# A change to a kernel

A Trainium2 kernel in raw Bass. Each change is traced through the code before it is run; then its result is given, and at the end why.

## The inputs

From the reference program:

~~~python
D_MODEL = 1024
BATCH = 1
SEQ = 256
DEPTH = 1
GDN_HEAD_K = 128
GDN_HEAD_V = 128
GDN_HEADS = D_MODEL // GDN_HEAD_V
GDN_CONV = 4
GDN_CHUNK = 64
GDN_QK_DIM = GDN_HEADS * GDN_HEAD_K
GDN_V_DIM = GDN_HEADS * GDN_HEAD_V
GDN_CONV_DIM = 2 * GDN_QK_DIM + GDN_V_DIM
ATT_HEAD_DIM = 128
ATT_HEADS = D_MODEL // ATT_HEAD_DIM
ATT_KV_HEADS = 2
ATT_Q_DIM = ATT_HEADS * ATT_HEAD_DIM
ATT_KV_DIM = ATT_KV_HEADS * ATT_HEAD_DIM
IDX_HEADS = 8
IDX_DIM = 64
TOPK_MAX = 256
Q_BLOCK = 128
ROPE_THETA = 500000.0
ROPE_FRACTION = 4
D_FF = 4 * D_MODEL
EPS = 1e-6
IN_SPLITS = (GDN_CONV_DIM, GDN_V_DIM, GDN_HEADS, GDN_HEADS,
             ATT_Q_DIM, ATT_KV_DIM, ATT_KV_DIM,
             IDX_HEADS * IDX_DIM, IDX_DIM, IDX_HEADS,
             D_MODEL, D_MODEL)
IN_PROJ_DIM = (GDN_CONV_DIM + GDN_V_DIM + 2 * GDN_HEADS + ATT_Q_DIM + 2 * ATT_KV_DIM
               + IDX_HEADS * IDX_DIM + IDX_DIM + IDX_HEADS + 2 * D_MODEL)
CHUNK = 64
HEAD_DIM = 64
N_RET_HEADS = 8
def setup_inputs(seed=0):
    out = dict(first_inputs(seed))
    for name, value in second_inputs(seed + 1).items():
        if name != "x":
            out[name + "_2"] = value
    return out
def setup_inputs(seed=0):
    import zlib
    import numpy as np
    out = dict(_drawn_inputs(seed))
    spreads = {}
    factors = {'gdn_norm_g': 7.23,
     'q_norm_g': 8.0,
     'k_norm_g': 8.0,
     'norm_mlp_g': 2.917,
     'g_mix_2': 4.637,
     'g_ret_out_2': 8.0,
     'g_fox_q_2': 8.0,
     'g_fox_k_2': 8.0,
     'g_xattn_2': 8.0,
     'g_mem_2': 8.0,
     'g_xq_2': 8.0,
     'g_xk_2': 8.0,
     'g_ffn_2': 15.438}
    for name, (base, spread) in spreads.items():
        noise = np.random.default_rng([zlib.crc32(name.encode()), seed]).standard_normal(out[name].shape)
        drawn = base * np.exp(spread * noise) if base else spread * noise
        out[name] = __import__('jax').numpy.asarray(drawn.astype(out[name].dtype))
    for name, factor in factors.items():
        out[name] = (out[name] * factor).astype(out[name].dtype)
    return out
~~~

## The kernel

This version passes the check below. Parts that the changes do not touch are left out, as marked.

~~~python
from contextlib import ExitStack
import concourse.bass as bass
from concourse import mybir
F32 = mybir.dt.float32
F32R = mybir.dt.float32r
ALU = mybir.AluOpType
ACT = mybir.ActivationFunctionType
AX_X = mybir.AxisListType.X
P = 128
SEQ = 256
NT = SEQ // P
D = 1024
KT = D // P
EPS = 1e-6
NCOL = 512
CK = 4
SLOTS = 4
DFF = 4096
# ... lines 19 to 29 left out
C_ID, C_ONES, C_CUM, C_ZERO, C_TRI, C_TRIX, C_NEG, C_LEV = 0, 128, 256, 384, 512, 640, 768, 896
# ... lines 31 to 68 left out
def retention_weights():
    import numpy as np
    w = np.zeros((P, 8 * 384), np.float32)
    s, t = np.arange(SEQ)[:, None], np.arange(SEQ)[None, :]
# ... lines 73 to 79 left out
def build(nc, x_in, norm_mix_g, w_in, conv_w, a_log, dt_bias, gdn_norm_g, q_norm_g, k_norm_g, w_out,
# ... lines 81 to 84 left out
    with ctx:
        def sb(name, shape, dt=F32, stack=None):
            return (stack or ctx).enter_context(nc.sbuf_tensor(name, shape, dt))
        named = {}
        def sem(name):
            if name not in named:
                named[name] = ctx.enter_context(nc.semaphore(name))
            return named[name]
        blocks = []
        def segment(name, w, first, widths, kt=KT):
            start = len(blocks)
            for width in widths:
                chunk0 = blocks[-1]["chunk0"] + blocks[-1]["chunks"] if blocks else 0
                blocks.append(dict(seg=name, w=w, col=first, n=width, kt=kt, chunk0=chunk0, chunks=-(-kt // CK)))
                first += width
# ... lines 100 to 106 left out
        B_O = segment("out", w_out[0], 0, [512] * 2)
        B_UP = segment("up", w_mlp_up[0], 0, [512] * 8)
        B_DN = segment("down", w_mlp_down[0], 0, [512] * 2, kt=DFF // P)
# ... lines 110 to 113 left out
        B_XO = segment("xo", w_xo_2[0], 0, [512] * 2)
        B_GU = len(blocks)
        for c in range(0, DFF2, 512):
            n = min(512, DFF2 - c)
            segment("gate2", w_gate_2[0], c, [n])
            segment("up2", w_up_2[0], c, [n])
        B_D2 = segment("down2", w_down_2[0], 0, [512] * 2, kt=DFF2 // P)
        B_END = len(blocks)
        EARLY = [B_O + 1, B_DN + 1, B_O2 + 1, B_XO + 1, B_D2 + 1]
        V_QG, V_KG, V_GN, V_DT, V_AL, V_BF, V_FQ, V_FK, V_XQ, V_XK, V_RO = 0, 128, 256, 384, 392, 400, 408, 472, 536, 792, 1048
        V_N = V_RO + NCOL
        with nc.sbuf_tensor("raw", [P, SLOTS, CK, NCOL], F32) as raw:
# ... lines 126 to 133 stand in the diff
        cw = sb("cw", [P, 4, 24])
        vec = sb("vec", [P, V_N])
        sm = sb("sm", [P, 640])
        ident = cst[:, C_ID:C_ID + P]
# ... lines 138 to 143 stand in the diff
        def root(name):
            return ROOTS.index(name) + 1
        MIXER = 24800
        a1 = ExitStack()
        ar = sb("mix1", [P, MIXER], F32, a1)
        a1.close()
# ... lines 150 to 156 stand in the diff
        a3.close()
        a4 = ExitStack()
        h2_hi = sb("h2_hi", [P, DFF2 // P, SEQ], F32R, a4)
        h2_lo = sb("h2_lo", [P, DFF2 // P, SEQ], F32R, a4)
        hid2 = sb("hid2", [P, NT, NCOL], F32, a4)
        sg2 = sb("sg2", [P, 2, NT, NCOL], F32, a4)
        a4.close()
        def view(base, at, *shape):
            n = 1
            for s in shape:
                n *= s
            v = base[:, at:at + n]
# ... lines 169 to 179 left out
        ZG = view(ar, 10416, NT, D)
        OA = view(ar, 12464, NT, 8, 128)
        TMP = view(ar, 14512, 2, NCOL)
        YT = view(ar, 15536, 24, SEQ)
# ... lines 184 to 186 left out
        qT = view(ar, 15536, 8, SEQ)
        kT = view(ar, 17584, 2, SEQ)
        iqT = view(ar, 18096, 4, SEQ)
        ikT = view(ar, 19120, SEQ)
        IKD = view(ar, 19376, NT, 2, 64)
        SC = view(ar, 19632, NT, SEQ)
        BIAS = view(ar, 20144, NT, SEQ)
        RT = view(ar, 20656, 4, NT * 160)
        RTI = view(ar, 21936, 4, NT * 72)
        RL = view(ar, 22512, 8, SEQ)
# ... lines 197 to 218 left out
        def st(at, n):
            return sm[:, at:at + n]
        SS, RS = st(0, 12), st(12, 12)
        HRS, QRS = st(24, 2), st(26, 2)
        SSA, RNA = st(28, 20), st(48, 20)
        IWS = st(68, 16)
        MX8 = st(84, 16)
        NEGM, SUMS, RSUM = st(100, 32), st(132, 32), st(164, 32)
        GA_, BT = st(196, 16), st(212, 16)
        SP = st(228, 48)
        GC = st(276, 32)
        EG, ED = st(340, 16), st(356, 16)
        KDF, BRK = st(372, 8), st(404, 16)
        RNE, VRK = st(308, 16), st(324, 16)
        SSK, RQK = st(420, 32), st(452, 32)
        SSO, RSO = st(484, 16), st(500, 16)
        FSQ, FQ = SP[:, 0:16], SP[:, 16:32]
        MHALF = st(540, 64)
        FL = st(608, 16).rearrange("p (t h) -> p t h", t=2)
        SSF, RNF = SSK, RQK
# ... lines 239 to 245 stand in the diff
        MG2 = view(ar2, 10256, NT, D)
        MEM = view(ar2, 12304, NT, D)
        T0 = 14352
        RT2 = view(ar2, T0, 4, NT * 512)
        rqT = view(ar2, T0, 4, SEQ)
        rkT = view(ar2, T0 + 1024, 4, SEQ)
        PT2 = view(ar2, T0 + 2048, 3072)
        RSQ = view(ar2, T0 + 1024, NT, NCOL)
        TG = view(ar2, 23632, NT, NCOL)
        SQR = view(ar2, 21584, NT, 16, 64)
        QA = view(ar2, 19472, NT, 8, 66)
        KA = view(ar2, 20528, NT, 8, 66)
        qaT = view(ar2, T0, 8, SEQ)
        kaT = view(ar2, T0 + 2048, 8, SEQ)
# ... lines 260 to 265 left out
        xqT = view(ar2, T0, 8, SEQ)
        xkT = view(ar2, T0 + 2048, 8, SEQ)
# ... lines 268 to 277 left out
        def at(base, step, i):
            return base if i is None else base + step * i
        def chunk_shape(b, c):
            return min(CK, blocks[b]["kt"] - CK * c), blocks[b]["n"]
        BY_POOL = {(b, 1) for b in (B_Q + 4, B_Q + 5)} | {(b, c) for b in range(B_GB + 1, B_Z + 2) for c in range(2)} | {(B_D2, 1)}
        assert all(c < blocks[b]["chunks"] for b, c in BY_POOL)
        def block_columns(b):
            first = blocks[b]["col"] - (A0 if blocks[b]["seg"] == "a" else 2048)
            return slice(first, first + blocks[b]["n"])
        def pool_chunk(b, c):
            return (b, c) in BY_POOL
        def low_parts(b, c):
            mine = pool_chunk(b, c)
            return sum(pool_chunk(e, d) == mine for e in range(b + 1) for d in range(blocks[e]["chunks"]) if (e, d) <= (b, c))
# ... lines 292 to 295 left out
        def half_bank(bank, lv):
            return bank[:, 0:SEQ].rearrange("p (a m h) -> p a m h", a=4, h=1 << lv)
# ... lines 298 to 300 left out
        def _(sp):
            def load(b, c, i=None):
# ... lines 303 to 305 left out
                if n >= SLOTS:
                    sp.wait_ge(sem("mm_done"), at(n - SLOTS + 1, 4, i))
# ... lines 308 to 325 left out
            for q in range(4):
                c, j = divmod(q, 2)
                cols = slice(SEQ * q, SEQ * q + SEQ)
                sp.dma_start(x[:, :, cols], x_in[0].rearrange("(t p) d -> p t d", p=P)[:, :, cols]).then_inc(sem(f"x_in{q}"), 16)
                src = blocks[0]["w"][2 * P * q:2 * P * q + 2 * P, blocks[0]["col"]:blocks[0]["col"] + NCOL]
                sp.dma_start(raw[:, c, 2 * j:2 * j + 2, :], src.rearrange("(k p) n -> p k n", p=P))\
                    .then_inc(sem(f"loaded{c}" if j else f"first{c}"), 16)
            b = 0
            while b < B_END:
                pairs = 0
                while (b >= 2 and b + 2 * pairs + 1 < B_END
                       and all(blocks[b + 2 * pairs + j]["seg"] == blocks[b]["seg"] and blocks[b + 2 * pairs + j]["n"] == NCOL
                               and blocks[b + 2 * pairs + j]["chunks"] == 2 for j in range(2))):
                    pairs += 1
                if pairs >= 2:
                    with sp.Fori(0, pairs) as i:
# ... lines 342 to 345 left out
                else:
                    for c in range(0 if b else 2, blocks[b]["chunks"]):
# ... lines 348 to 356 left out
        def _(pe):
            act_w = (s_hi, s_lo)
            def mm(b, i=None, stat=act_w, turned=None, hidden=None, quarters=None):
                blk = blocks[b]
                pairs = range(blk["kt"] // 2) if quarters is None else quarters
                if b >= 2 and pairs[0] == 0:
                    pe.wait_ge(sem("ev0"), at(b - 1, 2, i))
                    pe.wait_ge(sem("ev1"), at(b - 1, 2, i))
                for pair in pairs:
                    c = 2 * pair // CK
                    n = blk["chunk0"] + c
                    kn, width = chunk_shape(b, c)
                    if b == 0:
                        pe.wait_ge(sem("split_lo" if pair % 2 else "first_lo"), c + 1)
                    elif 2 * pair == CK * c:
                        pe.wait_ge(sem("split_lo_pool" if pool_chunk(b, c) else "split_lo"), at(low_parts(b, c), 4, i))
# ... lines 373 to 379 stand in the diff
                        o = G[b % 2][t][:, 0:width]
                        hi, lo = (s[:, kt, P * t:P * t + P] for s in stat)
                        wh, wl = (s[:, n % SLOTS, kt - CK * c, 0:width] for s in (w_hi, w_lo))
                        nc.tensor.matmul(o, hi, wh, start=kt == 0, stop=False)
                        nc.tensor.matmul(o, hi, wl, start=False, stop=False)
                        last = nc.tensor.matmul(o, lo, wh, start=False, stop=kt == blk["kt"] - 1)
                        if early and t == 0 and kt == blk["kt"] - 1:
                            last.then_inc(sem("first_tile"), 1)
                    if kt == CK * c + kn - 1:
                        last.then_inc(sem("mm_done"), 1)
            def turn(src, waits, banks=range(4)):
                for q in banks:
                    for s, v in waits(q):
                        pe.wait_ge(sem(s), v)
                    for kk in range(2):
                        for t in range(NT):
                            last = nc.tensor.transpose(M[q][:, (2 * kk + t) * P:(2 * kk + t + 1) * P], src(2 * q + kk, t), ident)
                    last.then_inc(sem("turn_pe"), 1)
            def xtile(kt, t):
                return x[:, t, P * kt:P * kt + P]
            def spin(n):
                for _ in range(n):
                    nc.tensor.matmul(G[1][0][:, :], idle[:, 0:P], idle[:, P:P + NCOL], start=True, stop=True)
# ... lines 403 to 405 left out
            nc.tensor.transpose(M[0][:, 0:8], hidden_rows[0:8, :], ident[0:8, 0:8]).then_inc(sem("vec_pe"), 1)
            turn(xtile, lambda q: [(f"x_in{q}", 16), ("vec_dve", 1)], banks=range(2))
            spin(2)
            mm(B_A, turned=4, quarters=[0])
            turn(xtile, lambda q: [(f"x_in{q}", 16)], banks=range(2, 4))
            mm(B_A, turned=4, quarters=[1, 2, 3])
            for k in range(1, 5):
                mm(B_A + k)
                if k == 3:
                    pe.wait_ge(sem("rows_in"), 16 * 6)
                    nc.tensor.transpose(M[0][:, 0:48], hidden_rows[0:48, :], ident[0:48, 0:48])
                    nc.tensor.transpose(M[0][:, 128:224], conv_rows[0:96, :], ident[0:96, 0:96]).then_inc(sem("vec_pe"), 1)
            mm(B_Q)
            def operands(banks):
                for e in banks:
                    if e >= 3:
                        pe.wait_ge(sem("relu"), 6)
# ... lines 423 to 425 left out
                    for j in range(1 if e == 2 else 2):
                        for t in range(NT):
# ... lines 428 to 432 left out
                            last = nc.tensor.transpose(o[:, (2 * j + t) * P:(2 * j + t + 1) * P], src, ident)
# ... lines 434 to 438 left out
            for t in range(NT):
                for par in (0, 1) if t == 0 else (1, 0):
                    for q in range(4):
                        bank = par if t == 0 else 2 * par + q // 2
                        if t == 1 and par == 0 and q % 2 == 0:
                            pe.wait_ge(sem("relu"), 2)
# ... lines 445 to 458 left out
            def attention(work, queries, keys, values, width, exps, exps_turned):
# ... lines 460 to 473 left out
                def turned(k):
# ... lines 475 to 503 left out
            pe.wait_ge(sem("relu"), 6)
# ... lines 505 to 510 left out
            pe.wait_ge(sem("ev0"), B_Q + 6)
            pe.wait_ge(sem("ev1"), B_Q + 6)
# ... lines 513 to 579 left out
            for k, lv in enumerate(LEVELS):
# ... lines 581 to 592 left out
                if lv != LEVELS[-1]:
                    if k == 0:
                        pe.wait_ge(sem("base_even"), 8 * NB)
                    for u in range(4):
                        pe.wait_ge(sem("inv_xt"), 4 * k + u + 1)
                        for q in range(4):
                            last = nc.tensor.transpose(M[u][:, P * q:P * q + P], XT[:, 4 * u + q, :], ident)
# ... lines 600 to 612 left out
            mm(B_GA + 1, quarters=[1])
# ... lines 614 to 637 left out
                    last = nc.tensor.matmul(M[half][:, P * q:P * q + P], YT[:, h, P:2 * P], ST[:, h, :], start=True, stop=True)
                last.then_inc(sem("o_pe"), 1)
            for half in range(2):
                pe.wait_ge(sem("st_v"), half + 1)
                for q in range(4):
                    h = 4 * half + q
                    last = nc.tensor.matmul(M[2 + half][:, P * q:P * q + P], QK[:, 8 + h, :], UV[:, 1, h, :], start=True, stop=True)
                last.then_inc(sem("o_pe"), 1)
            mm(B_GA + 1, quarters=[2, 3])
            for half in range(2):
                turn(lambda kt, t: O1[:, t, kt, :], lambda q: [("o_done", 1 + q // 2)], banks=range(2 * half, 2 * half + 2))
# ... lines 649 to 681 stand in the diff
            for e in range(4):
                for j in range(2):
                    for t in range(NT):
                        c = (RQ if e < 2 else RK) + P * (2 * (e % 2) + j)
                        last = nc.tensor.transpose(M[e][:, (2 * j + t) * P:(2 * j + t + 1) * P], P2R[:, t, c:c + P], ident)
                last.then_inc(sem("retT"), 1)
            mm(B_2 + 4)
            mm(B_2 + 5)
            pe.wait_ge(sem("ret_act"), 2)
            pe.wait_ge(sem("ret_dve"), 2)
# ... lines 692 to 720 left out
            turn(lambda kt, t: MEM[:, t, P * kt:P * kt + P], lambda q: [("ret_oc", q - 1)] if q >= 2 else [])
            mm(B_KV, turned=20)
            mm(B_KV + 1, quarters=[0])
# ... lines 724 to 727 left out
            mm(B_KV + 1, quarters=[1, 2, 3])
# ... lines 729 to 751 left out
            turn(xtile, lambda q: [("ev0", B_O2 + 1 + q // 2), ("ev1", B_O2 + 1 + q // 2), ("turn_lo", 24)])
            def cross_operands(banks):
                for e in banks:
                    if e >= 4:
                        pe.wait_ge(sem("xT_act" if e % 2 == 0 else "xT_dve"), (e - 4) // 2 + 1)
                        pe.wait_ge(sem("ev0"), B_XQ + 1 + (e - 4) // 2)
                        pe.wait_ge(sem("ev1"), B_XQ + 1 + (e - 4) // 2)
# ... lines 759 to 783 left out
            turn(xtile, lambda q: [("ev0", B_XO + 1 + q // 2), ("ev1", B_XO + 1 + q // 2), ("turn_lo", 32)])
            def hidden2(p, i=None, q_n=2):
                pe.wait_ge(sem("hid2_sq"), at(p + 1, 1, i))
                for q in range(q_n):
                    if p >= 1 or i is not None:
                        pe.wait_ge(sem("hid2_lo"), at(2 * (p - 1) + q + 1, 2, i))
# ... lines 790 to 811 left out
        def _(act):
# ... lines 813 to 818 left out
            def split(b, c, i=None):
                n = blocks[b]["chunk0"] + c
                kn, width = chunk_shape(b, c)
                act.wait_ge(sem(f"loaded{n % SLOTS}"), at(16 * (n // SLOTS + 1), 16, i))
                nc.scalar.activation(w_hi[:, n % SLOTS, 0:kn, 0:width], raw[:, n % SLOTS, 0:kn, 0:width], ACT.Copy)\
                    .then_inc(sem("split_hi"), 1)
            def begin(b, i=None):
                for c in range(2, blocks[b]["chunks"]):
                    split(b, c, i)
                if b + 1 < B_END:
                    for c in range(2):
                        split(b + 1, c, i)
            def mm_finished(b, i=None):
                act.wait_ge(sem("mm_done"), at(blocks[b]["chunk0"] + blocks[b]["chunks"], 4, i))
            def project(b, dst, scale, i=None):
                mm_finished(b, i)
                nc.scalar.activation(dst, G[b % 2][0][:, 0:blocks[b]["n"]], ACT.Copy, scale=scale).then_inc(sem("ev0"), 1)
# ... lines 836 to 851 left out
            act.dma_start(ident, consts[:, C_ID:C_ID + P]).then_inc(sem("ident_in"), 16)
            act.dma_start(hidden_rows[0:8, :], norm_mix_g[0].rearrange("(k p) -> k p", p=P)).then_inc(sem("ident_in"), 16)
            for q in range(4):
                c, j = divmod(q, 2)
                act.wait_ge(sem(f"loaded{c}" if j else f"first{c}"), 16)
# ... lines 857 to 872 left out
            act.wait_ge(sem("ev1"), 5)
            act.wait_ge(sem("ev0"), 5)
# ... lines 875 to 897 left out
            nc.scalar.activation(RL[:, 0:8:2, 0:P], M[0].rearrange("p (a b) -> p a b", a=4), ACT.Relu).then_inc(sem("relu"), 1)
            act.wait_ge(sem("scores"), 2)
            nc.scalar.activation(RL[:, 1:8:2, 0:P], M[1].rearrange("p (a b) -> p a b", a=4), ACT.Relu).then_inc(sem("relu"), 1)
            begin(B_Q + 2)
            act.wait_ge(sem("acc"), 1)
            for n, (bank, h0) in enumerate(((2, 1), (3, 5), (0, 0), (1, 4))):
                act.wait_ge(sem("scores"), 3 + n)
                nc.scalar.activation(RL[:, h0:h0 + 3:2, :], M[bank].rearrange("p (a b) -> p a b", a=2), ACT.Relu).then_inc(sem("relu"), 1)
# ... lines 906 to 941 left out
            def taken_back(e):
# ... lines 943 to 945 left out
                bank = M[3]
# ... lines 947 to 955 left out
            for e in range(13):
# ... lines 957 to 964 left out
                if e >= 1:
                    act.wait_ge(sem("conv_dve"), e)
                    bank = M[(e - 1) % 3].rearrange("p (a b) -> p a b", a=2)
                    nc.scalar.activation(bank, YT[:, 2 * e - 2:2 * e, :], ACT.Tanh, scale=0.5).then_inc(sem("conv_tanh"), 1)
                if e in (4, 8):
                    b = B_GB + (e == 8)
                    for t in range(NT):
                        gate(b, G[b % 2][t][:, :], t, HRS[:, t:t + 1]).then_inc(sem("gb_tanh"), 1)
# ... lines 973 to 987 left out
            for u in range(4):
                act.wait_ge(sem("gdn_kq"), u + 1)
                for q in range(4):
                    n = 4 * u + q
                    ins = nc.scalar.activation(QK[:, n, :], M[(u + 2) % 4][:, P * q:P * q + P], ACT.Copy, scale=RQK[:, 16 + n:17 + n])
# ... lines 993 to 999 left out
            for k, lv in enumerate(LEVELS):
                for u in range(4):
# ... lines 1002 to 1004 left out
                    nc.scalar.activation(blocks_of(PS[:, 4 * u:4 * u + 4, :], lv, 0), half_bank(M[u], lv), ACT.Copy).then_inc(sem("inv_pc"), 1)
                if lv != LEVELS[-1]:
                    for u in range(4):
# ... lines 1008 to 1011 left out
                        nc.scalar.activation(old, new, ACT.Copy).then_inc(sem("inv_x"), 1)
                        if lv == 4 and u < 2:
                            gate(B_GA, TMP[:, u], u, HRS[:, u:u + 1], []).then_inc(sem(f"ev{u}"), 1)
            for half in range(2):
# ... lines 1016 to 1018 left out
                nc.scalar.activation(WT[:, 4 * half:4 * half + 4, :], M[half].rearrange("p (a b) -> p a b", a=4), ACT.Copy, scale=-1.0).then_inc(sem("gdn_wc"), 1)
            for half in range(2):
                act.wait_ge(sem("st_kv"), half + 1)
                nc.scalar.activation(ST[:, 4 * half:4 * half + 4, :], M[2 + half].rearrange("p (a b) -> p a b", a=4), ACT.Copy).then_inc(sem("st_new"), 1)
            def output_squares(t):
                for h in range(8):
                    ins = nc.scalar.activation(junk[:, P * h:P * h + P], O1[:, t, h, :], ACT.Square, accum_out=SSO[:, 8 * t + h:8 * t + h + 1])
                ins.then_inc(sem("o_sq"), 1)
            for half in range(2):
                act.wait_ge(sem("o_pe"), half + 1)
                sig(nc.scalar.activation(O1[:, 0, 4 * half:4 * half + 4, :], M[half].rearrange("p (a b) -> p a b", a=4), ACT.Copy), "o_copied")
            own("o_copied")
            act.wait_ge(sem("back_act"), 8)
            output_squares(0)
            act.wait_ge(sem("o_sq"), 1)
            act.wait_ge(sem("o_raw"), 2)
            output_squares(1)
            for t in range(NT):
                gate(B_GA + 1, TMP[:, t], t, HRS[:, t:t + 1], [("gate_used", 1)]).then_inc(sem(f"ev{t}"), 1)
            act.wait_ge(sem("o_sq"), 2)
            turn_hi()
            begin(B_O)
            begin(B_O + 1)
            turn_hi(NORMS["mlp"])
# ... lines 1043 to 1068 stand in the diff
            turn_hi(NORMS["mix2"])
            act.wait_ge(sem("ev0"), B_2)
            act.wait_ge(sem("ev1"), B_2)
            act.dma_start(WR, ret_w).then_inc(sem("ret_w_in"), 16)
            act.dma_start(MEM, mem_2[0].rearrange("(t p) d -> p t d", p=P)).then_inc(sem("mem_in"), 16)
            squares(2, x)
            act.wait_ge(sem("root"), root("mix2"))
            rs2 = RS[:, 4:5]
            for k in range(4):
                begin(B_2 + k)
                project(B_2 + k, P2R[:, 0, NCOL * k:NCOL * k + NCOL], rs2)
            begin(B_2 + 4)
            for e, dst in ((0, rqT[:, 0:2, :]), (2, rkT[:, 0:2, :])):
                act.wait_ge(sem("retT"), e + 1)
                nc.scalar.activation(dst, M[e].rearrange("p (a b) -> p a b", a=2), ACT.Copy).then_inc(sem("ret_act"), 1)
# ... lines 1084 to 1087 left out
            act.wait_ge(sem("ev0"), B_2 + 6)
            act.wait_ge(sem("ev1"), B_2 + 6)
            for t in range(NT):
                ins = nc.scalar.activation(SQR[:, t], P2F[:, t, 0:1024].rearrange("p (h d) -> p h d", d=64), ACT.Square)
# ... lines 1092 to 1095 left out
            for t in range(NT):
                act.wait_ge(sem("ret_o"), t + 1)
                nc.scalar.activation(MG2[:, t, 0:NCOL], M[2 + t][:, :], ACT.Copy).then_inc(sem("ret_oc"), 1)
# ... lines 1099 to 1102 left out
            act.wait_ge(sem("ev0"), B_2 + 4)
            act.wait_ge(sem("ev1"), B_2 + 4)
            nc.scalar.activation(TG, P2R[:, :, RG:RG + NCOL], ACT.Tanh, scale=0.5).then_inc(sem("rg_tanh"), 1)
            act.wait_ge(sem("ret_cen"), 1)
            nc.scalar.activation(RSQ, MG2[:, :, 0:NCOL], ACT.Square).then_inc(sem("ret_sq"), 1)
# ... lines 1108 to 1112 left out
            rs4 = RS[:, 6:7]
# ... lines 1114 to 1116 left out
            for e in range(0, 8, 2):
                act.wait_ge(sem("foxT_pe"), e + 1)
                dst = (qaT if e < 4 else kaT)[0:66, 2 * (e % 4):2 * (e % 4) + 2, :]
                nc.scalar.activation(dst, M[e % 4][0:66, :].rearrange("p (a b) -> p a b", a=2), ACT.Copy).then_inc(sem("foxT_act"), 1)
# ... lines 1121 to 1131 left out
            act.wait_ge(sem("ev0"), B_O2)
            act.wait_ge(sem("ev1"), B_O2)
            nc.scalar.activation(SQX, KV[:, :, 0:D], ACT.Square).then_inc(sem("x_sqk"), 1)
            begin(B_O2 + 1)
            turn_hi(NORMS["xattn"])
            act.wait_ge(sem("ev0"), B_XQ)
            act.wait_ge(sem("ev1"), B_XQ)
            squares(4, x)
            act.wait_ge(sem("root"), root("xattn"))
            for k in range(2):
                begin(B_XQ + k)
                project(B_XQ + k, XQ[:, 0, NCOL * k:NCOL * k + NCOL], RS[:, 8:9])
                act.wait_ge(sem("ev0"), B_XQ + k + 1)
                act.wait_ge(sem("ev1"), B_XQ + k + 1)
# ... lines 1146 to 1154 left out
                for e in (4 * k, 4 * k + 2):
                    act.wait_ge(sem("xT_pe"), e + 1)
                    dst = (xkT if e < 4 else xqT)[:, 2 * (e % 4):2 * (e % 4) + 2, :]
                    nc.scalar.activation(dst, M[e % 4].rearrange("p (a b) -> p a b", a=2), ACT.Copy).then_inc(sem("xT_act"), 1)
# ... lines 1159 to 1165 left out
            act.wait_ge(sem("ev0"), B_GU)
            act.wait_ge(sem("ev1"), B_GU)
            squares(5, x)
            act.wait_ge(sem("root"), root("ffn"))
            def gate_tanh(p, i=None):
# ... lines 1171 to 1173 left out
                for t in range(NT):
                    if i is not None or p > 0:
                        act.wait_ge(sem(f"ev{t}"), at(b - 1, 2, i))
                    nc.scalar.activation(sg2[:, 0, t, 0:n], G[b % 2][t][:, 0:n], ACT.Tanh, scale=RS5H[:, t:t + 1]).then_inc(sem("gate_tanh"), 1)
            def scale_hidden(p, i=None):
                n = blocks[B_GU + 2 * p]["n"]
                for t in range(NT):
                    act.wait_ge(sem(f"ev{t}"), at(B_GU + 2 * p + 2, 2, i))
                    ins = nc.scalar.activation(hid2[:, t, 0:n], hid2[:, t, 0:n], ACT.Copy, scale=RS5Q[:, t:t + 1])
                ins.then_inc(sem("hid2_sq"), 1)
            def hidden2_hi(p, i=None, q_n=2):
                for q in range(q_n):
                    act.wait_ge(sem("hid2_pe"), at(2 * p + q + 1, 2, i))
# ... lines 1187 to 1213 left out
        def _(dve):
# ... lines 1215 to 1219 left out
            def link(ins):
                sig(ins, "dve_step")
                dve.wait_ge(sem("dve_step"), seen["dve_step"])
            def split(b, c, i=None):
# ... lines 1224 to 1227 left out
                dve.wait_ge(sem("split_hi"), at(n + 1, 4, i))
                s = n % SLOTS
                V.tensor_tensor(w_lo[:, s, 0:kn, 0:width], raw[:, s, 0:kn, 0:width], w_hi[:, s, 0:kn, 0:width].bitcast(F32), ALU.subtract)\
                    .then_inc(sem("split_lo"), 1)
            def begin(b, i=None):
                for c in range(2, blocks[b]["chunks"]):
                    split(b, c, i)
                if b + 1 < B_END:
                    for c in range(2):
                        split(b + 1, c, i)
            def mm_finished(b, i=None):
                dve.wait_ge(sem("mm_done"), at(blocks[b]["chunk0"] + blocks[b]["chunks"], 4, i))
            def project(b, dst, scale, i=None):
                mm_finished(b, i)
                V.tensor_scalar(dst, G[b % 2][1][:, 0:blocks[b]["n"]], scale, None, ALU.mult).then_inc(sem("ev1"), 1)
            def residual(b, half, last=False):
                for t in range(NT):
                    if b in EARLY and t == 0:
                        dve.wait_ge(sem("first_tile"), EARLY.index(b) + 1)
                    else:
                        mm_finished(b)
                    cols = x[:, t, NCOL * half:NCOL * half + NCOL]
                    ins = V.tensor_tensor(cols, G[b % 2][t][:, :], cols, ALU.add)
                    ins.then_inc(sem("x_final") if last else sem(f"ev{t}"), 1)
            def turn_lo(norm=None, banks=range(4)):
                for q in banks:
                    dve.wait_ge(sem("turn_hi"), seen.get("turn_lo", 0) + 1)
# ... lines 1255 to 1257 left out
                    else:
                        for kk in range(2):
                            kt = 2 * q + kk
# ... lines 1261 to 1263 left out
            def mean_squares(norm):
                dve.wait_ge(sem("stat_ss"), 2 * norm + 2)
                V.tensor_scalar(RS[:, 2 * norm:2 * norm + 2], SS[:, 2 * norm:2 * norm + 2], 1 / D, EPS, ALU.mult, ALU.add).then_inc(sem("root_asked"), 1)
# ... lines 1267 to 1276 left out
            for q in range(4):
# ... lines 1278 to 1281 left out
                V.tensor_tensor(w_lo[:, c, k, :], raw[:, c, k, :], w_hi[:, c, k, :].bitcast(F32), ALU.subtract)\
                    .then_inc(sem("split_lo" if j else "first_lo"), 1)
# ... lines 1284 to 1298 left out
            dve.wait_ge(sem("ev0"), 5)
            dve.wait_ge(sem("ev1"), 5)
# ... lines 1301 to 1309 left out
            V.tensor_scalar(SSA, SSA, 1 / P, EPS, ALU.mult, ALU.add).then_inc(sem("root_asked"), 1)
# ... lines 1311 to 1326 left out
            for t in range(NT):
                ns = P * (t + 1)
                dve.wait_ge(sem("relu"), 2 if t == 0 else 6)
# ... lines 1330 to 1371 left out
            def attention(work, scale, width, mask, lm, pts, dst):
# ... lines 1373 to 1391 left out
                def turned(k):
# ... lines 1393 to 1425 left out
            def z_block(b, half):
                for t in range(NT):
                    dve.wait_ge(sem("z_tanh"), 2 * half + t + 1)
                    cols = ZG[:, t, NCOL * half:NCOL * half + NCOL]
                    V.scalar_tensor_tensor(cols, cols, 1.0, G[b % 2][t][:, :], ALU.add, ALU.mult).then_inc(sem(f"ev{t}"), 1)
# ... lines 1431 to 1441 left out
            for e in range(16):
# ... lines 1443 to 1458 left out
                if e in (5, 9):
                    b = B_GB + (e == 9)
                    cols = slice(NCOL * (e == 9), NCOL * (e == 9) + NCOL)
                    for t in range(NT):
                        dve.wait_ge(sem("gb_tanh"), 2 * (b - B_GB) + t + 1)
                        V.scalar_tensor_tensor(oa[:, t, cols], G[b % 2][t][:, :], 1.0, oa[:, t, cols], ALU.add, ALU.mult).then_inc(sem(f"ev{t}"), 1)
                if e == 12:
                    z_block(B_Z, 0)
                    dve.wait_ge(sem("back_act"), 8)
                    V.tensor_scalar(SSK, SSK, 0.25, EPS, ALU.mult, ALU.add).then_inc(sem("root_asked"), 1)
# ... lines 1469 to 1479 left out
            def decayed(dst, u, factors, name):
                bank = M[(u + 2) % 4]
# ... lines 1482 to 1508 left out
            def gate_a(b, half):
                cols = slice(NCOL * half, NCOL * half + NCOL)
                for t in range(NT):
                    dve.wait_ge(sem(f"ev{t}"), b + 1)
                    ins = V.scalar_tensor_tensor(ZG[:, t, cols], TMP[:, t], 1.0, ZG[:, t, cols], ALU.add, ALU.mult)
                sig(ins, "gate_used")
            for k, lv in enumerate(LEVELS):
# ... lines 1516 to 1521 left out
                if k == 0:
                    for t in range(NT):
                        dve.wait_ge(sem(f"ev{t}"), B_Z + 2)
# ... lines 1525 to 1537 left out
            def output_norm(t):
# ... lines 1539 to 1541 left out
                V.tensor_scalar(SSO[:, c], SSO[:, c], EPS, None, ALU.add).then_inc(sem("root_asked"), 1)
# ... lines 1543 to 1556 left out
            for half in range(2):
                hh = slice(4 * half, 4 * half + 4)
                dve.wait_ge(sem("o_pe"), 5 + half)
                sig(V.tensor_tensor(O1[:, 1, hh, :], M[2 + half].rearrange("p (a b) -> p a b", a=4), O1[:, 1, hh, :], ALU.add), "o_raw")
# ... lines 1561 to 1566 left out
            cols, o = halves[0]
            sig(V.scalar_tensor_tensor(o, oa[:, :, cols], 0.5, o, ALU.mult, ALU.add), "o_done")
            cols, o = halves[1]
            for t in range(NT):
                dve.wait_ge(sem(f"ev{t}"), B_GA + 2)
                link(V.scalar_tensor_tensor(o[:, t], TMP[:, t], 1.0, o[:, t], ALU.add, ALU.mult))
                ins = V.scalar_tensor_tensor(o[:, t], oa[:, t, cols], 0.5, o[:, t], ALU.mult, ALU.add)
                if t == 0:
                    turn_lo(banks=range(2))
            sig(ins, "o_done")
            turn_lo(banks=range(2, 4))
            begin(B_O)
            residual(B_O, 0)
            begin(B_O + 1)
            residual(B_O + 1, 1)
# ... lines 1582 to 1619 stand in the diff
            rs2 = RS[:, 5:6]
            for k in range(4):
                begin(B_2 + k)
                project(B_2 + k, P2R[:, 1, NCOL * k:NCOL * k + NCOL], rs2)
                if k == 1:
                    dve.wait_ge(sem("ev0"), B_2 + 2)
                    dve.wait_ge(sem("ev1"), B_2 + 2)
                    qk = P2R[:, :, 0:1024].rearrange("p t (h d) -> p t h d", d=64)
                    cr, sr = (spread(cst[:, C_ROPE_R + 64 * n:C_ROPE_R + 64 * n + 64].rearrange("p (t d) -> p t d", t=2), 2, 16) for n in range(2))
                    pr = [RT2[:, n].rearrange("p (t h d) -> p t h d", t=2, h=16) for n in range(4)]
                    sig(rotate(qk[:, :, :, 0:32], qk[:, :, :, 32:64], cr, sr, pr, V, link), "ret_rot")
# ... lines 1631 to 1647 left out
            link(V.tensor_reduce(SSF, SQR.rearrange("p t h d -> p (t h) d"), AX_X, ALU.add))
            V.tensor_scalar(SSF, SSF, 1 / 64, EPS, ALU.mult, ALU.add).then_inc(sem("root_asked"), 1)
# ... lines 1650 to 1653 left out
            for t in range(NT):
                dve.wait_ge(sem("ret_oc"), t + 1)
                ins = V.tensor_reduce(MU[:, 8 * t:8 * t + 8], ret[t], AX_X, ALU.add)
            link(ins)
            turn_lo(NORMS["mem"])
# ... lines 1659 to 1661 left out
            for t in range(NT):
                ins = V.tensor_tensor(ret[t], ret[t], spread(MU[:, 8 * t:8 * t + 8], 2, 64), ALU.subtract)
            ins.then_inc(sem("ret_cen"), 1)
            dve.wait_ge(sem("ev0"), B_2 + 8)
            dve.wait_ge(sem("ev1"), B_2 + 8)
            link(V.tensor_tensor(sp2, P2F[:, :, 1536:1544], spread(vec[:, V_BF:V_BF + 8], 1, 2), ALU.add))
# ... lines 1668 to 1670 left out
            link(V.tensor_reduce(VAR, RSQ.rearrange("p t (h d) -> p (t h) d", d=64), AX_X, ALU.add))
            V.tensor_scalar(VAR, VAR, 1 / 64, EPS, ALU.mult, ALU.add).then_inc(sem("root_asked"), 1)
            dve.wait_ge(sem("f_ln"), 1)
            V.tensor_tensor(FL.rearrange("p t h -> p (t h)"), FL.rearrange("p t h -> p (t h)"), SP[:, 16:32], ALU.subtract).then_inc(sem("fox_f"), 1)
# ... lines 1675 to 1729 left out
            V.tensor_scalar(SSX, SSX, 1 / 256, EPS, ALU.mult, ALU.add).then_inc(sem("root_asked"), 1)
# ... lines 1731 to 1745 left out
            for k in range(2):
                begin(B_XQ + k)
                project(B_XQ + k, XQ[:, 1, NCOL * k:NCOL * k + NCOL], RS[:, 9:10])
                for e in (4 * k + 1, 4 * k + 3):
# ... lines 1750 to 1752 left out
                    if e == 5:
                        dve.wait_ge(sem("x_sqq"), 2)
                        V.tensor_scalar(SSX, SSX, 1 / 256, EPS, ALU.mult, ALU.add).then_inc(sem("root_asked"), 1)
# ... lines 1756 to 1770 left out
            V.tensor_tensor(RS5Q, RS5H, RS[:, 10:12], ALU.mult).then_inc(sem("rs5"), 1)
            def gate_mul(p, i=None):
                b = B_GU + 2 * p
                n = blocks[b]["n"]
                for t in range(NT):
                    dve.wait_ge(sem("gate_tanh"), at(2 * p + t + 1, 2, i))
                    V.scalar_tensor_tensor(sg2[:, 1, t, 0:n], sg2[:, 0, t, 0:n], 1.0, G[b % 2][t][:, 0:n], ALU.add, ALU.mult).then_inc(sem(f"ev{t}"), 1)
            def up_mul(p, i=None):
# ... lines 1779 to 1781 left out
                for t in range(NT):
                    dve.wait_ge(sem(f"ev{t}"), at(b, 2, i))
                    if i is not None or p > 0:
                        dve.wait_ge(sem("hid2_pe"), at(2 * p, 2, i))
                    V.tensor_tensor(hid2[:, t, 0:n], sg2[:, 1, t, 0:n], G[b % 2][t][:, 0:n], ALU.mult).then_inc(sem(f"ev{t}"), 1)
            def hidden2_lo(p, i=None, q_n=2):
                for q in range(q_n):
                    dve.wait_ge(sem("hid2_hi"), at(2 * p + q + 1, 2, i))
                    kk = bass.ds(at(4 * p + 2 * q, 4, i), 2)
# ... lines 1791 to 1818 left out
        def _(pool):
# ... lines 1820 to 1834 left out
            pool.wait_ge(sem("mm_done"), 3)
# ... lines 1836 to 1845 left out
            pool.wait_ge(sem("ev0"), 5)
            pool.wait_ge(sem("ev1"), 5)
# ... lines 1848 to 1935 left out
~~~

## The check

Each version is built for the chip and then run in the instruction-level simulator with its race detector on. The run must end, and the outputs must be finite and agree with the reference within bounds. A version can fail by a data race, a semaphore race, a deadlock, NaN or inf, wrong values, a read of memory that it has not written, or a refusal by the build. The simulator fills memory that was never written with NaN and refuses most reads of bytes that still belong to an earlier tile. The race detector takes semaphore waits and drains, with what follows from them, as order. Queue order serves between TensorE's matmuls and transposes, except in the row-tile case below; on another engine it does not order a compute instruction's write after an earlier compute instruction's read, whatever the distance. It also counts as data races, when nothing orders them, two engines on one PSUM bank and 32-partition quadrant, reads included; two matmuls from different row tiles of one tiling mode into one bank and quadrant; and two Pool instructions in which different Q7 cores both read or both write the same 16 partitions, the cores being counted from each operand's start partition. A wait on an engine's compute instruction covers its earlier compute instructions. Most reads of SBUF or PSUM bytes last written under another tensor's name are refused, padding included.

## Change 1, to the kernel above

~~~diff
--- before.py
+++ after.py
@@ -126,8 +126,8 @@
             pass
         w_lo = sb("w_lo", [P, SLOTS, CK, NCOL], F32R)
         w_hi = sb("w_hi", [P, SLOTS, CK, NCOL], F32R)
-        s_hi = sb("s_hi", [P, KT, SEQ], F32R)
-        s_lo = sb("s_lo", [P, KT, SEQ], F32R)
+        s_both = sb("s_both", [P, KT, 2, SEQ], F32R)
+        s_hi, s_lo = s_both[:, :, 0, :], s_both[:, :, 1, :]
         x = sb("x", [P, NT, D])
         cst = sb("cst", [P, C_N])
         gains = sb("gains", [P, 6, KT])
@@ -138,6 +138,7 @@
         junk = sb("junk", [P, D], mybir.dt.bfloat16)
         G = [[ctx.enter_context(nc.psum_tensor(f"gemm{s}{t}", [P, NCOL], F32)) for t in range(NT)] for s in range(2)]
         M = [ctx.enter_context(nc.psum_tensor(f"mixbank{i}", [P, NCOL], F32)) for i in range(4)]
+        UP_BANKS = [[G[0][0], G[0][1], G[1][0], G[1][1]], M]
         NORMS = dict(mix=0, mlp=1, mix2=2, xattn=3, mem=4, ffn=5)
         NORM_NAMES = ("mix", "mlp", "mix2", "mem", "xattn", "ffn")
         ROOTS = ("mix", "att", "gdn", "o0", "o1", "mlp", "mix2", "fox", "mem", "ret", "xk", "xattn", "xq", "ffn")
@@ -150,7 +151,7 @@
         a2 = ExitStack()
         hT_hi = sb("hT_hi", [P, DFF // P, SEQ], F32R, a2)
         hT_lo = sb("hT_lo", [P, DFF // P, SEQ], F32R, a2)
-        hid = sb("hid", [P, 2, NT, NCOL], F32, a2)
+        hid = sb("hid", [P, 8, SEQ], F32, a2)
         a2.close()
         a3 = ExitStack()
         ar2 = sb("mix2", [P, MIXER], F32, a3)
@@ -239,7 +240,7 @@
         SSX, RNX = st(28, 8), st(48, 16)
         XSC = st(68, 8)
         MU, VAR, RSTD = GA_, BT, EG
-        RS5H, RS5Q = st(624, 2), st(626, 2)
+        RS5H, RS5Q, RS1Q = st(624, 2), st(626, 2), st(628, 2)
         P2R = view(ar2, 0, NT, 2048)
         P2F = view(ar2, 4096, NT, W2 - 2048)
         WR = view(ar2, 7184, 3072)
@@ -373,7 +374,7 @@
                     if turned is not None:
                         pe.wait_ge(sem("turn_lo"), turned - KT // 2 + pair + 1)
                     if hidden is not None:
-                        pe.wait_ge(sem(hidden), pair + 1)
+                        pe.wait_ge(sem(hidden), (2 if hidden == "hid_lo" else 1) * (pair + 1))
                     early = b in EARLY and 2 * pair == blk["kt"] - 2
                     tiles = [(kt, t) for kt in (2 * pair, 2 * pair + 1) for t in range(NT)]
                     for kt, t in sorted(tiles, key=lambda tile: tile[1]) if early else tiles:
@@ -649,33 +650,46 @@
                 mm(B_O, turned=8, quarters=range(1) if half == 0 else range(1, 4))
             mm(B_O + 1)
             turn(xtile, lambda q: [("ev0", B_O + 1 + q // 2), ("ev1", B_O + 1 + q // 2), ("turn_lo", 8)])
-            def hidden(b, i=None):
-                pe.wait_ge(sem("hid_sq"), at(b + 1, 2, i))
-                for q in range(2):
-                    bank = M[2 * (b % 2) + q]
-                    if b >= 2 or i is not None:
-                        pe.wait_ge(sem("hid_lo"), at(2 * (b - 2) + q + 1, 4, i))
-                    for kk in range(2):
-                        for t in range(NT):
-                            c = P * (2 * q + kk)
-                            last = nc.tensor.transpose(bank[:, (2 * kk + t) * P:(2 * kk + t + 1) * P], hid[:, b % 2, t, c:c + P], ident)
-                    last.then_inc(sem("hid_pe"), 1)
-            mm(B_UP, turned=12)
-            mm(B_UP + 1)
-            hidden(0)
-            mm(B_UP + 2)
-            hidden(1)
-            with pe.Fori(0, 2) as i:
+            def up(b, i=None):
+                first = b == 0 and i is None
+                if b < 2 and i is None:
+                    pe.wait_ge(sem("ev0"), B_UP)
+                    pe.wait_ge(sem("ev1"), B_UP)
+                else:
+                    pe.wait_ge(sem("ev0"), at(B_UP + b - 1, 2, i))
+                    pe.wait_ge(sem("ev1"), at(B_UP + b - 1, 2, i))
+                if b == 1 and i is None:
+                    pe.wait_ge(sem("turn_lo"), 12)
+                def tile_products(kt, f):
+                    n = blocks[B_UP + b]["chunk0"] + kt // CK
+                    o = UP_BANKS[b % 2][f]
+                    wh, wl = (w[:, n % SLOTS, kt % CK, P * f:P * f + P] for w in (w_hi, w_lo))
+                    nc.tensor.matmul(o[:, :], wh, s_both[:, kt].rearrange("p a b -> p (a b)"), start=kt == 0, stop=False)
+                    return nc.tensor.matmul(o[:, 0:SEQ], wl, s_hi[:, kt, :], start=False, stop=kt == KT - 1)
+                pe.wait_ge(sem("split_lo"), at(low_parts(B_UP + b, 0), 4, i))
+                for kt in range(CK):
+                    if first and kt % 2 == 0:
+                        pe.wait_ge(sem("turn_lo"), 12 - KT // 2 + kt // 2 + 1)
+                    for f in range(4):
+                        last = tile_products(kt, f)
+                last.then_inc(sem("mm_done"), 1)
+                pe.wait_ge(sem("split_lo"), at(low_parts(B_UP + b, 1), 4, i))
+                if first:
+                    pe.wait_ge(sem("turn_lo"), 12)
+                for f in range(4):
+                    for kt in range(CK, KT):
+                        last = tile_products(kt, f)
+                    if f < 3:
+                        last.then_inc(sem("up_pe"), 1)
+                last.then_inc(sem("mm_done"), 1)
+            up(0)
+            up(1)
+            with pe.Fori(0, 3) as i:
                 for j in range(2):
-                    mm(B_UP + 3 + j, i)
-                    hidden(2 + j, i)
-            mm(B_UP + 7)
-            hidden(6)
-            mm(B_DN, stat=(hT_hi, hT_lo), hidden="hid_lo", quarters=[0, 1])
-            hidden(7)
-            mm(B_DN, stat=(hT_hi, hT_lo), hidden="hid_lo", quarters=range(2, DFF // P // 2))
+                    up(2 + j, i)
+            mm(B_DN, stat=(hT_hi, hT_lo), hidden="hid_lo")
             mm(B_DN + 1, stat=(hT_hi, hT_lo))
-            turn(xtile, lambda q: [("ev0", B_DN + 1 + q // 2), ("ev1", B_DN + 1 + q // 2), ("hid_lo", 16)])
+            turn(xtile, lambda q: [("ev0", B_DN + 1 + q // 2), ("ev1", B_DN + 1 + q // 2), ("hid_lo", 32)])
             for j in range(4):
                 mm(B_2 + j, turned=None if j else 16)
             pe.wait_ge(sem("ret_rot"), 1)
@@ -1043,26 +1057,18 @@
             act.wait_ge(sem("ev0"), B_UP)
             act.wait_ge(sem("ev1"), B_UP)
             squares(1, x)
-            def square_hidden(b, i=None):
-                for t in range(NT):
-                    act.wait_ge(sem(f"ev{t}"), at(B_UP + b + 1, 2, i))
-                    ins = nc.scalar.activation(hid[:, b % 2, t], hid[:, b % 2, t], ACT.Square)
-                ins.then_inc(sem("hid_sq"), 1)
             def hidden_hi(b, i=None):
-                for q in range(2):
-                    act.wait_ge(sem("hid_pe"), at(2 * b + q + 1, 4, i))
-                    nc.scalar.activation(hT_hi[:, bass.ds(at(4 * b + 2 * q, 8, i), 2), :], M[2 * (b % 2) + q].rearrange("p (a b) -> p a b", a=2), ACT.Copy)\
+                for f in range(4):
+                    act.wait_ge(sem("hid_sq"), at(4 * b + f + 1, 8, i))
+                    nc.scalar.activation(hT_hi[:, bass.ds(at(4 * b + f, 8, i), 1), :], hid[:, 4 * (b % 2) + f:4 * (b % 2) + f + 1, :], ACT.Copy)\
                         .then_inc(sem("hid_hi"), 1)
             begin(B_UP)
-            square_hidden(0)
+            hidden_hi(0)
             with act.Fori(0, 3) as i:
                 for j in range(2):
                     begin(B_UP + 1 + j, i)
-                    hidden_hi(j, i)
-                    square_hidden(1 + j, i)
+                    hidden_hi(1 + j, i)
             begin(B_UP + 7)
-            hidden_hi(6)
-            square_hidden(7)
             hidden_hi(7)
             begin(B_DN)
             begin(B_DN + 1)
@@ -1582,38 +1588,52 @@
             turn_lo(NORMS["mlp"])
             mean_squares(1)
             dve.wait_ge(sem("root"), root("mlp"))
-            def relu(b, i=None):
-                mm_finished(B_UP + b, i)
-                for t in range(NT):
-                    if i is not None or b >= 2:
-                        dve.wait_ge(sem("hid_pe"), at(2 * (b - 2) + 2, 4, i))
-                    V.tensor_scalar(hid[:, b % 2, t], G[(B_UP + b) % 2][t][:, :], RS[:, 2 + t:3 + t], 0.0, ALU.mult, ALU.max).then_inc(sem(f"ev{t}"), 1)
-            def hidden_lo(b, i=None):
-                for q in range(2):
-                    dve.wait_ge(sem("hid_hi"), at(2 * b + q + 1, 4, i))
-                    kk = bass.ds(at(4 * b + 2 * q, 8, i), 2)
-                    V.tensor_tensor(hT_lo[:, kk, :], M[2 * (b % 2) + q].rearrange("p (a b) -> p a b", a=2), hT_hi[:, kk, :].bitcast(F32), ALU.subtract)\
-                        .then_inc(sem("hid_lo"), 1)
+            def hidden_low(b, f, i=None):
+                dve.wait_ge(sem("hid_hi"), at(4 * b + f + 1, 8, i))
+                kt = bass.ds(at(4 * b + f, 8, i), 1)
+                n = 4 * (b % 2) + f
+                V.tensor_tensor(hT_lo[:, kt, :], hid[:, n:n + 1, :], hT_hi[:, kt, :].bitcast(F32), ALU.subtract).then_inc(sem("hid_lo"), 1)
+            def relu_squares(b, i=None):
+                for f in range(4):
+                    if f < 3:
+                        dve.wait_ge(sem("up_pe"), at(3 * b + f + 1, 6, i))
+                    else:
+                        mm_finished(B_UP + b, i)
+                    o, h = UP_BANKS[b % 2][f], hid[:, 4 * (b % 2) + f, :]
+                    V.tensor_copy(h, o[:, SEQ:2 * SEQ]).then_inc(sem("up_half"), 1)
+                    dve.wait_ge(sem("up_half"), at(4 * b + f + 1, 8, i))
+                    ins = V.tensor_tensor(h, o[:, 0:SEQ], h, ALU.add)
+                    if f % 2 == 0:
+                        ins.then_inc(sem("up_sum"), 1)
+                        dve.wait_ge(sem("up_sum"), at(2 * b + f // 2 + 1, 4, i))
+                    else:
+                        ins.then_inc(sem(f"ev{f // 2}"), 1)
+                        dve.wait_ge(sem(f"ev{f // 2}"), at(B_UP + b + 1, 2, i))
+                    V.scalar_tensor_tensor(h, h, 0.0, h, ALU.max, ALU.mult).then_inc(sem("hid_sq"), 1)
+                    if f >= 1:
+                        hidden_low(b, f - 1, i)
             begin(B_UP)
-            relu(0)
-            begin(B_UP + 1)
-            relu(1)
-            hidden_lo(0)
-            begin(B_UP + 2)
-            relu(2)
-            hidden_lo(1)
-            with dve.Fori(0, 2) as i:
+            relu_squares(0)
+            hidden_low(0, 3)
+            with dve.Fori(0, 3) as i:
                 for j in range(2):
-                    begin(B_UP + 3 + j, i)
-                    relu(3 + j, i)
-                    hidden_lo(2 + j, i)
+                    begin(B_UP + 1 + j, i)
+                    relu_squares(1 + j, i)
+                    hidden_low(1 + j, 3, i)
             begin(B_UP + 7)
-            relu(7)
-            hidden_lo(6)
-            hidden_lo(7)
+            relu_squares(7)
+            hidden_low(7, 3)
+            V.tensor_tensor(RS1Q, RS[:, 2:4], RS[:, 2:4], ALU.mult).then_inc(sem("rs1"), 1)
+            dve.wait_ge(sem("rs1"), 1)
             for j in range(2):
                 begin(B_DN + j)
-                residual(B_DN + j, j)
+                for t in range(NT):
+                    if j == 1 and t == 0:
+                        dve.wait_ge(sem("first_tile"), EARLY.index(B_DN + 1) + 1)
+                    else:
+                        mm_finished(B_DN + j)
+                    cols = x[:, t, NCOL * j:NCOL * j + NCOL]
+                    V.scalar_tensor_tensor(cols, G[(B_DN + j) % 2][t][:, :], RS1Q[:, t:t + 1], cols, ALU.mult, ALU.add).then_inc(sem(f"ev{t}"), 1)
             turn_lo(NORMS["mix2"])
             mean_squares(2)
             dve.wait_ge(sem("root"), root("mix2"))
~~~

### Trace

1. Hunks in order.
- `s_hi` and `s_lo` become strided views of one `s_both [P, KT, 2, SEQ]`, of the same total size.
- `UP_BANKS`: the four G banks for even b, the four M banks for odd b.
- `hid` becomes `[P, 8, SEQ]`, 2048 floats per partition as before.
- `RS1Q` takes `sm` columns 628 and 629.
- `mm` scales its `hid_lo` wait by two.
- PE: `up` replaces the up-projection `mm` and `hidden`; semaphores `up_pe`, `mm_done`; final `turn` waits `hid_lo` 32.
- ACT: `square_hidden` goes; `hidden_hi` copies `hid` to `hT_hi` per feature tile.
- DVE: `relu_squares` and `hidden_low`, with `up_half`, `up_sum`, `hid_sq`, `rs1`; the down residual is scaled by `RS1Q`.

2. Mathematics. `up` takes `wh` (128 features) as stationary and the 512 columns hi|lo as moving. The output has features on partitions: columns 0:256 hold wh·s_hi, columns 256:512 hold wh·s_lo. The second matmul adds wl·s_hi to 0:256. The sum of the halves is the same three products as in `mm`. `scalar_tensor_tensor(h, h, 0.0, h, ALU.max, ALU.mult)` gives relu(u)·u = relu(u)². The old relu(rs·u)² is rs²·relu(u)² for positive rs. The rs² depends only on the token, and the down output has tokens on partitions, so `RS1Q[:, t:t + 1]` restores it. Values agree.

3. Accumulation. Is anything cleared midway? At kt=0 the first matmul has `start=True` over the bank's 512 columns; all later ones have `start=False`. One bank holds one group. No matmul with `stop=True` writes the half SEQ:512; the Trainium skill's PSUM page states that last_mm has no observable effect, and that hardware allows a synchronised read of a partial sum. Moving 512 and stationary 128 columns are within the TensorE limits, and the output is exactly one 2 KiB bank.

4. Bank reuse by PE. `up(0)` takes G; `ev0`, `ev1` >= B_UP mean that the residuals of B_O and B_O+1 finished. `up(1)` takes M: `turn_lo` >= 12 puts the reads of the normalised turn behind it. `up(2)` waits for B_UP+1, reached when the DVE sums of f=1 (`ev0`) and f=3 (`ev1`) of block 0 complete; the latter covers f=0 and f=2. In the loop j=1, i=2 (block 7): `at(B_UP+2, 2, 2)` = B_UP+6, the value that block 5 gives. `mm(B_DN)` waits for B_DN-1 = B_UP+7, block 6's last sum; `mm(B_DN + 1)` waits for B_DN, block 7's. The M turn afterwards waits for at least B_DN+1. All banks are free in time.

5. PE against DVE within a block. After the first chunk PE finishes f=0 and raises `up_pe`, then writes bank f=1 while DVE reads bank 0. Different banks. DVE waits 3b+f+1, step 6: block 0 gives 1, 2, 3, then `mm_finished` for f=3; block 3 (j=0, i=1; base b=1) gives 4+6 = 10, matching 3·3+1. No same-bank overlap.

6. Weight slots. Each `up` raises `mm_done` once after all four tiles of chunk 0 and once after chunk 1, two per block as before. Slots n%4 repeat every two blocks, matching the loop step of 4 on `split_lo` and `mm_done`; no up block is in `BY_POOL`. The PE waits for `split_lo` before both chunks. Turned operands: kt=0 waits for 9, kt=2 for 10, then 12 before kt=4; the same thresholds as `mm` used.

7. DVE chain. `tensor_copy` writes `h` and raises `up_half`; wait 4b+f+1; the sum reads PSUM and `h`, one PSUM input only; then a wait on `up_sum` (f=0: 2b+1, f=2: 2b+2) or `ev`; then the square. Every same-engine read-after-write has its own semaphore. Middle trip, b=2 in code, i=1 (block 4), f=2: `up_sum` 2·2+1+1+4 = 10, and blocks 0 to 3 give 8, so block 4's f=2 gives the tenth. The counts hold.

8. Does block b overwrite `hid` while block b-2 is still read? Slots alternate on b%2. ACT's read is covered because `hidden_low(b-2, f)` waited for `hid_hi` 4(b-2)+f+1. DVE's own read in `hidden_low` needs a wait, since queue order does not order a write after a read. Block b-1 waits on `up_half` increments issued after `hidden_low(b-2, 3)`, and a wait covers the engine's earlier instructions. Closed by `dve.wait_ge(sem("up_half"), ...)`.

9. Hi/lo handshake. ACT waits for `hid_sq` 4b+f+1, copies to hT index 4b+f, raises `hid_hi`; DVE f=1 then subtracts tile 0. For the loop's last trip (block 6) ACT uses base b=2, i=2: index 8+f+16 = 24+f, right. Total `hid_lo` is 32. Down pair p needs tiles 2p and 2p+1, thus `hid_lo` >= 2p+2; `2 * (pair + 1)` matches, and the final turn asks for 32.

10. Deadlock? DVE inside block 0 waits for ACT's `hidden_hi(0)`, which comes after ACT `begin(B_UP)`; that needs loads freed by B_O+1, already finished. ACT `begin(B_UP + 1)` needs block 0's chunks, which PE has finished by then. At the tail, `mm(B_DN)` pair 4 needs chunk 2, split in `begin(B_DN)` after `hidden_low(7, 3)`; that depends on `up(7)`, earlier on PE. ACT has the matching order. No cycle appears.

11. Removed waits and aliases. ACT no longer waits on `ev`, but `hid_sq` follows the sums. `hid` is written before it is read under its own name; hT likewise. RT2 later overlays `hid` at 16384; the `rs1` wait covers the last `hidden_low`, and `hid_hi` covers ACT. `RS1Q` lies after RS5Q (626, 627) inside 640 columns; it is written from `RS[:, 2:4]` after the `root` wait and read after `rs1`. The residual has one PSUM tensor, one SBUF tensor and a pointer scalar, which is legal. The `first_tile` condition for B_DN+1 is kept. Other uses of `s_hi` in `turn_hi` and `turn_lo` are left out; the printed uses index it as a view can be indexed.

12. Weighing. No count, bank or alias fails. The riskiest new access is the reuse of `hid` and of the eight banks with a two-block period; `up_half`, and `ev1` on the f=3 sum, close them. Some residue lies in left-out uses of `s_hi` and in the half of each group that no `stop=True` matmul writes. The forecast is a pass.

Verdict before the run: it passes the check (chance of passing: 84 in 100).

### Result

The version passed the check. It also gave the right result on a Trainium2 chip.

## Why change 1 passed

A near version failed with a data race:

~~~text
RaceCondition: Single-core race (core 0)
READ(hid) without proper synchronization with prior op WRITE(hid) which is DVE instruction #476, but this READ is only synchronized with DVE instructions through #471.
Prior Instruction I-6877 : DVE TensorCopy wait:S[up_pe]>=R[DVE_tmp_6874] out=[dt.float32@hid_set+1024:[[2048, 128], [1, 256]]] in=[dt.float32@mixbank0_set+256:[[512, 128], [1, 256]]]  update:S[dve_step]++1
Current Instruction I-6879 : DVE TensorTensor wait:S[dve_step]>=137 out=[dt.float32@hid_set+1024:[[2048, 128], [1, 256]]] in=[dt.float32@mixbank0_set:[[512, 128], [1, 256]], dt.float32@hid_set+1024:[[2048, 128], [1, 256]]] op=AluOpType.add  update:S[dve_step]++1
~~~

From that version to this one:

~~~diff
--- before.py
+++ after.py
@@ -1601,9 +1601,10 @@
                         mm_finished(B_UP + b, i)
                     o, h = UP_BANKS[b % 2][f], hid[:, 4 * (b % 2) + f, :]
-                    ins = V.tensor_copy(h, o[:, SEQ:2 * SEQ])
-                    link(ins)
+                    V.tensor_copy(h, o[:, SEQ:2 * SEQ]).then_inc(sem("up_half"), 1)
+                    dve.wait_ge(sem("up_half"), at(4 * b + f + 1, 8, i))
                     ins = V.tensor_tensor(h, o[:, 0:SEQ], h, ALU.add)
                     if f % 2 == 0:
-                        link(ins)
+                        ins.then_inc(sem("up_sum"), 1)
+                        dve.wait_ge(sem("up_sum"), at(2 * b + f // 2 + 1, 4, i))
                     else:
                         ins.then_inc(sem(f"ev{f // 2}"), 1)
~~~

The chain copy, sum, square in `relu_squares` rewrites the same `h` on one engine, inside `dve.Fori(0, 3)`, so, on semaphores that are not lowered here, each read needs a wait whose value grows with the trip, or an explicit drain. `dve.wait_ge(sem("up_half"), at(4 * b + f + 1, 8, i))` supplies such a wait: four copies per block, eight per trip. `up_sum` does the same with two sums per block and step 4.

The near version used `link(ins)`, which waits for `seen["dve_step"]`, a number fixed when the body is traced once. The message shows it: the TensorCopy's wait is a register, `S[up_pe]>=R[DVE_tmp_6874]`, but the TensorTensor's is the constant `S[dve_step]>=137`. The pair is bank mixbank0 and hid offset 1024, that is b odd, f=0: the loop's j=0. A first trip would meet 137 in its own copy; on a later trip the count is already past it, so the add reads `hid` with order only through #471, not #476. The trip is likely the second; the message does not name it.

The message decides the case; the Trainium skill's VectorE page agrees that DRAIN does not make a same-engine read after write safe.

The trace in hindsight. Step 7 decided it: it recounted the loop-scaled waits (up_sum 10 for block 4, f=2), which is exactly what separates this version from the near one. It did not name a fixed count as the risk.

Step 6 is false in "the same thresholds as `mm` used": `mm` with turned=12 waits 9, 10, 11, 12 for its four pairs, while `up` waits 9, 10, then 12 before kt=4. The change is stricter, so harmless.

Step 11's doubt about left-out uses of `s_hi` and the one about step 3's half that no `stop=True` matmul writes are settled by the pass in the simulator and the right result on the chip. Step 6's "no up block is in `BY_POOL`" rests on left-out definitions of `B_Q`, `B_GB` and `B_Z`.

To carry over. When dependent same-engine instructions move into a hardware loop such as `Fori`, check that each wait between them, on a semaphore that is not reset or lowered in the loop, has a value that grows by the increments per trip; on such a semaphore a count fixed at tracing orders only the first trip.
